# A change to a kernel

A Trainium2 kernel in raw Bass. Each change is traced through the code before it is run; then its result is given, and at the end why.

## The inputs

From the reference program:

~~~python
D_MODEL = 1024
BATCH = 1
SEQ = 512
DEPTH = 2
N_META = 16
EXPAND = 2
D_INNER = EXPAND * D_MODEL
N_A = DEPTH // 2
N_B = DEPTH - N_A
GLA_HEADS = 4
GLA_DK_TOTAL = D_INNER // 2
GLA_HEAD_K = GLA_DK_TOTAL // GLA_HEADS
GLA_HEAD_V = D_INNER // GLA_HEADS
GLA_GATE_RANK = 16
GLA_GATE_NORMALIZER = 16.0
GLA_CHUNK = 16
GLA_IN_COLS = 2 * GLA_DK_TOTAL + D_INNER + GLA_GATE_RANK + D_INNER
FOX_HEADS = 16
FOX_HEAD_DIM = D_INNER // FOX_HEADS
FOX_BLOCK = 128
FOX_IN_COLS = 2 * D_INNER
KV_COLS = 2 * D_INNER + FOX_HEADS
RMS_EPS = 1e-6
NEG_INF = -1e30
kernel_name = "gla_fox_yoco_meta_hybrid"
_drawn_inputs = setup_inputs
def setup_inputs(seed: int = 0) -> dict:
    key = jax.random.key(seed)
    ks = jax.random.split(key, 16)
    f32 = jnp.float32
    nrm = lambda k, shape, scale: jax.random.normal(k, shape, f32) * scale
    return {
        "x": nrm(ks[0], (BATCH, SEQ, D_MODEL), 1.0),
        "meta_tokens": nrm(ks[1], (N_META, D_MODEL), 1.0),
        "norm_g": 1.0 + nrm(ks[2], (DEPTH, D_MODEL), 0.02),
        "gla_w_in": nrm(ks[3], (N_A, D_MODEL, GLA_IN_COLS), D_MODEL ** -0.5),
        "gla_w_gate_up": nrm(ks[4], (N_A, GLA_GATE_RANK, GLA_DK_TOTAL), GLA_GATE_RANK ** -0.5),
        "gla_b_gate": nrm(ks[5], (N_A, GLA_DK_TOTAL), 0.02),
        "gla_head_norm_g": 1.0 + nrm(ks[6], (N_A, GLA_HEAD_V), 0.02),
        "gla_w_out": nrm(ks[7], (N_A, D_INNER, D_MODEL), 0.5 * D_INNER ** -0.5),
        "kv_norm_g": 1.0 + nrm(ks[8], (D_MODEL,), 0.02),
        "fox_w_kv": nrm(ks[9], (D_MODEL, KV_COLS), D_MODEL ** -0.5),
        "fox_b_forget": nrm(ks[10], (FOX_HEADS,), 0.02),
        "fox_w_in": nrm(ks[11], (N_B, D_MODEL, FOX_IN_COLS), D_MODEL ** -0.5),
        "fox_w_out": nrm(ks[12], (N_B, D_INNER, D_MODEL), 0.5 * D_INNER ** -0.5),
        "final_norm_g": 1.0 + nrm(ks[13], (D_MODEL,), 0.02),
    }
def setup_inputs(seed=0):
    import zlib
    import numpy as np
    out = dict(_drawn_inputs(seed))
    spreads = {}
    factors = {'norm_g': 4.274,
     'gla_b_gate': 8.0,
     'gla_head_norm_g': 8.0,
     'kv_norm_g': 8.0,
     'fox_b_forget': 8.0,
     'final_norm_g': 2.746}
    for name, (base, spread) in spreads.items():
        noise = np.random.default_rng([zlib.crc32(name.encode()), seed]).standard_normal(out[name].shape)
        drawn = base * np.exp(spread * noise) if base else spread * noise
        out[name] = __import__('jax').numpy.asarray(drawn.astype(out[name].dtype))
    for name, factor in factors.items():
        out[name] = (out[name] * factor).astype(out[name].dtype)
    return out
~~~

## The kernel

This version passes the check below. Parts that the changes do not touch are left out, as marked.

~~~python
import concourse.bass as bass
from concourse import mybir
from contextlib import ExitStack
F32 = mybir.dt.float32
F32R = mybir.dt.float32r
I32 = mybir.dt.int32
ALU = mybir.AluOpType
ACT = mybir.ActivationFunctionType
AX = mybir.AxisListType
P = 128
D_MODEL = 1024
D_INNER = 2 * D_MODEL
META = 16
SEQ = 512
T = META + SEQ
HALF = T // 2
KT = D_MODEL // P
BLK = 128
NBLK = SEQ // BLK
# ... lines 20 to 23 left out
CT, VT = GLA_DK // P, GLA_DV // P
GLA_Q_SCALE = GLA_DK ** -0.5
GATE_NORM = 16.0
RANK = 16
FOX_HEADS = 16
FOX_Q_SCALE = (D_INNER // FOX_HEADS) ** -0.5
YT = D_INNER // P
# ... lines 31 to 46 left out
A_LAST = 1344
A_ALL = 1360
# ... lines 49 to 55 left out
AF_ALL = 1408
EXPS = ["qd", "kd", "q32", "k32", "q64", "k64", "kb", "qb", "eb", "qm", "km"]
DIFS = ["32", "64", "128", "end"]
MULS = ["qd", "q32", "q64", "qj3", "qj2", "qj1", "qj0", "qc2", "qc1", "qc0", "qm", "kd", "k32", "k64", "kb", "km"]
ROOTS = ["x", "h0", "h1", "h2", "h3", "x2", "first", "second"]
HS = SEQ // 2
WARM = 12
R_HI, R_MID, R_LO, R_ALL = 0, 32, 64, 64 + META
ROOT_AT, CUM_AT = 272, 432
# ... lines 65 to 71 stand in the diff
    more = [f"k{h + 1}", f"q{h + 1}"] if h + 1 < FOX_HEADS else []
    jobs = [f"r{h}"] + more[:1] + more[1:] + [f"a{h}"] + ([f"x{h + 1}"] if more else [])
    return jobs + ([f"v{h + 2}"] if h + 2 < FOX_HEADS else [])
JOBS = (["LOW"] + [j for h in range(GLA_HEADS) for j in gla_jobs(h)] + [f"W{d}" for d in range(KT)]
        + ["k0", "LOWF", "q0", "v0", "x0", "v1"] + [j for h in range(FOX_HEADS) for j in fox_step(h)] + [f"w{d}" for d in range(KT)])
JOB = {j: n for n, j in enumerate(JOBS)}
PLACE, BEFORE = {}, {}
_slots = 0
for _job in JOBS:
    if _job[0] == "A" or _job in ("G00", "G01"):
# ... lines 82 to 84 left out
    elif _job[0] in "XG" or _job in ("LOW", "K00", "LOWF"):
# ... lines 86 to 98 left out
def two(ap):
    return ap.rearrange("p (h n) -> p h n", h=2)
def program(nc, xT, consts, vecs, w_low, w_up, w_all, w_f, out):
    with ExitStack() as c:
        def sb(name, shape, dt=F32, on=c):
            return on.enter_context(nc.sbuf_tensor(name, shape, dt))
        def sem(name):
            return c.enter_context(nc.semaphore(name))
        psum = c.enter_context(nc.psum_tensor("psum", [P, 8 * BANK], F32))
        cst = sb("cst", [P, C_ALL])
        vec = sb("vec", [P, V_ALL])
# ... lines 110 to 114 left out
        y_lo = sb("y_lo", [P, YT, T], F32R)
# ... lines 116 to 119 left out
        rstd = sb("rstd", [P, T])
        rtok = sb("rtok", [P, NBLK + 1])
        f_raw = sb("f_raw", [P, KT, RANK])
        f_w = sb("f_w", [P, KT, 48], F32R)
        zeros = sb("zeros", [P, P])
        with ExitStack() as one:
# ... lines 126 to 130 left out
            s1 = sb("s1", [P, CT, T], F32, one)
            s2 = sb("s2", [P, CT, T], F32, one)
# ... lines 133 to 144 left out
            gv_hi = sb("gv_hi", [P, NBLK + 1, P], F32R, one)
            gv_lo = sb("gv_lo", [P, NBLK + 1, P], F32R, one)
            gsr = sb("gsr", [P, 2, T], F32, one)
            with ExitStack() as two_:
                g_hi = sb("g_hi", [P, A_ALL], F32R, two_)
                g_lo = sb("g_lo", [P, A_ALL], F32R, two_)
            with ExitStack() as two_:
                low_raw = sb("low_raw", [P, KT, RANK], F32, two_)
# ... lines 153 to 181 left out
        glow, glow_b = y[0:RANK, 11, :], y[0:RANK, 8, :]
        up = y[0:RANK, 9:11, :].rearrange("p a n -> p (a n)")[:, 0:D_INNER // 2]
        g_stack = y_lo[0:R_ALL, 12, :]
        up_stack = y_lo[0:R_ALL, 13:15, :].rearrange("p a n -> p (a n)")[:, 0:D_INNER // 2]
# ... lines 186 to 189 left out
        z_lo = y_lo[:, :, 0:SEQ]
# ... lines 191 to 197 left out
        def halves(b, rows=P):
            return psum[0:rows, b * BANK:(b + 2) * BANK].rearrange("p (h n) -> p h n", h=2)[:, :, 0:HALF]
        def slot(job):
            return PLACE[job]
        def joined(b):
            return psum[:, (b + 1) * BANK - BLK:(b + 1) * BANK + T - BLK]
        sums = nc.dram_tensor("sums", (FOX_HEADS, T), F32, kind="Internal").ap()
        x_loaded = [sem(f"x_loaded{k}") for k in range(KT)]
        w_loaded = [sem(f"w_loaded{n}") for n in range(LO_RING)]
        ones_loaded = sem("ones_loaded")
        first_loaded, first_hi, first_lo = (sem(n) for n in ("first_loaded", "first_hi", "first_lo"))
        vec_loaded, low_loaded, cst_loaded, up_loaded, f_loaded, stored = (
            sem(n) for n in ("vec_loaded", "low_loaded", "cst_loaded", "up_loaded", "f_loaded", "stored"))
        hi_made, lo_made = sem("hi_made"), sem("lo_made")
        job_done, half_done, sums_done, score_done, rtok_done, prob_done = (
# ... lines 213 to 224 stand in the diff
        fsq_made, facc_made = sem("fsq_made"), sem("facc_made")
        f_copied, f_sum, f_logit, f_abs, f_exp, f_ln, f_min, f_log, f_cum, cum_done, cum_made, sums_kept, sub_loaded, sub_made, pads = (
            sem(n) for n in ("f_copied", "f_sum", "f_logit", "f_abs", "f_exp", "f_ln", "f_min", "f_log", "f_cum", "cum_done",
                             "cum_made", "sums_kept", "sub_loaded", "sub_made", "pads"))
        kf_made, khi_made, klo_made, qf_made, qhi_made, qlo_made, biased = (
            sem(n) for n in ("kf_made", "khi_made", "klo_made", "qf_made", "qhi_made", "qlo_made", "biased"))
        fvt_made, fvhi_made, fvlo_made, fr_made, fsilu_made = (
            sem(n) for n in ("fvt_made", "fvhi_made", "fvlo_made", "fr_made", "fsilu_made"))
        max_made, prob_made, inv_made, prob_scaled, ahi_made, alo_made, fy_made, zhi_made, zlo_made = (
            sem(n) for n in ("max_made", "prob_made", "inv_made", "prob_scaled", "ahi_made", "alo_made", "fy_made", "zhi_made", "zlo_made"))
        o_made, osq_made, oacc_made, scaled, final_made, tail_done = (
            sem(n) for n in ("o_made", "osq_made", "oacc_made", "scaled", "final_made", "tail_done"))
        def wait_slot(pe, job):
            b = BEFORE[job]
            if b is None:
                return
            kind = b[0]
            if b == "LOW":
                pe.wait_ge(glow_summed, 1)
            elif b == "LOWF":
                pe.wait_ge(f_sum, 1)
# ... lines 246 to 253 stand in the diff
                    pe.wait_ge(k_made, 2 * h + n + 1)
                elif kind == "V":
                    pe.wait_ge(vt_made, 4 * h + n + 1)
                elif kind == "R":
                    pe.wait_ge(r_made, 4 * h + n + 1)
                elif kind == "X":
                    pe.wait_ge(vlo_made, 4 * h + n + 1)
                else:
# ... lines 262 to 288 left out
        def done(eng, job):
            eng.wait_ge(job_done, JOB[job] + 1)
        block = c.enter_context(nc.Block())
        @block.sync
        def _(sp):
            def load(n):
                if n >= LO_RING:
                    wait_chunk_used(sp, n - LO_RING)
                sp.dma_start(raw[:, n % LO_RING, :], w_all[n]).then_inc(w_loaded[n % LO_RING], 16)
            sp.dma_start(vec[:], vecs).then_inc(vec_loaded, 16)
            sp.dma_start(low_raw[:], w_low).then_inc(low_loaded, 16)
            for k in range(KT):
                sp.dma_start(hT[:, k, :], xT[:, k, :]).then_inc(x_loaded[k], 16)
                if k == 0:
                    sp.dma_start(raw[:, 0, 0:CH // 2], w_all[0, :, 0:CH // 2]).then_inc(first_loaded, 16)
# ... lines 304 to 314 stand in the diff
                    sp.wait_ge(biased, NBLK * h)
                else:
                    sp.wait_ge(f_cum, 1)
                    sp.dma_start(sums, fb).then_inc(sums_kept, 16)
                    sp.wait_ge(sums_kept, 16)
                for b in range(NBLK):
                    n = KEYS[b]
                    sp.dma_start(sub[:, SUB_AT[b]:SUB_AT[b] + n], sums[h:h + 1, 0:n].to_broadcast([P, n])).then_inc(sub_loaded, 16)
# ... lines 323 to 325 left out
                if n in spread:
                    spread_sums(spread[n])
                load(n)
            for half in range(2):
                c0 = half * HS
                for d in range(0, KT, 2):
                    sp.wait_ge(final_made, half * KT + d + 2)
                    sp.dma_start(out[:, d:d + 2, c0:c0 + HS], hT[:, d:d + 2, META + c0:META + c0 + HS]).then_inc(stored, 16)
# ... lines 334 to 339 stand in the diff
                for b in range(NBLK):
                    diag = sub[:, SUB_AT[b] + KEYS[b] - BLK:SUB_AT[b] + KEYS[b]]
                    nc.gpsimd.tensor_tensor(diag, diag, above, ALU.add).then_inc(sub_made, 1)
        @block.scalar
        def _(act):
            def split(n):
                if n >= len(CHUNKS):
                    return
# ... lines 348 to 350 left out
                nc.scalar.activation(w_hi[:, n % HI_RING, :], raw[:, n % LO_RING, :], ACT.Copy).then_inc(hi_made, 1)
            def ahead(name):
                split(CHUNK[name] + AHEAD)
            def root(name, n_values, half=None):
                n = ROOTS.index(name)
                act.wait_ge(sums_done, n + 1)
                if n:
                    act.wait_ge(rstd_made, n)
                dst = two(sq[:, 0, :]) if half is None else sq[:, 0, half * HS:half * HS + HS]
                src = halves(4) if half is None else bank(4 + half, 0, HS)
                nc.scalar.activation(dst, src, ACT.Sqrt, scale=1.0 / n_values, bias=eps[:]).then_inc(rooted, 1)
            act.wait_ge(vec_loaded, 16)
            act.wait_ge(low_loaded, 16)
            act.wait_ge(zeroed, 2)
            nc.scalar.activation(rtok[:, 0:1], eps[:], ACT.Sqrt)
            act.wait_ge(zeroed, 3)
            nc.scalar.activation(low_w[:, :, 0:RANK], low_raw[:], ACT.Copy).then_inc(low_hi, 1)
            for k in range(KT):
                act.wait_ge(x_loaded[k], 16)
                nc.scalar.activation(xh[:, k, :], hT[:, k, :], ACT.Copy, scale=vec[:, G_NORM0 + k:G_NORM0 + k + 1]).then_inc(xh_made, 1)
                if k == 0:
                    act.wait_ge(first_loaded, 16)
                    nc.scalar.activation(w_hi[:, 0, 0:CH // 2], raw[:, 0, 0:CH // 2], ACT.Copy).then_inc(first_hi, 1)
                if k == 2:
                    act.wait_ge(w_loaded[0], 16)
                    nc.scalar.activation(w_hi[:, 0, CH // 2:CH], raw[:, 0, CH // 2:CH], ACT.Copy).then_inc(hi_made, 1)
            split(1)
            for k in range(KT):
                if k >= 2:
                    act.wait_ge(added, max(1, k - 2))
                nc.scalar.activation(sq[:, k % 2, :], hT[:, k, :], ACT.Square).then_inc(squared, 1)
            done(act, "LOW")
            nc.scalar.activation(two(glow_b), psum[32:32 + RANK, slot("LOW") * BANK:(slot("LOW") + 2) * BANK].rearrange("p (h n) -> p h n", h=2)[:, :, 0:HALF],
# ... lines 384 to 403 stand in the diff
                act.wait_ge(g_exp, h + 1)
                nc.scalar.activation(s1[:], s1[:], ACT.Ln, bias=1.0).then_inc(g_ln, 1)
            def dif(h, name):
                act.wait_ge(dif_made, h * len(DIFS) + DIFS.index(name) + 1)
            def gla_value(h, v):
                done(act, f"V{h}{v}")
                if 4 * h + v >= 2:
                    done(act, f"X{h}{v - 2}" if v >= 2 else f"X{h - 1}{v + 2}")
                nc.scalar.activation(two(gvt2[v % 2]), halves(slot(f"V{h}{v}")), ACT.Copy).then_inc(vt_made, 1)
            def decays(h):
# ... lines 414 to 416 left out
                nc.scalar.activation(qd[:], s1[:, :, 0:SEQ], ACT.Exp, scale=1 / GATE_NORM).then_inc(exp_made, 1)
                nc.scalar.activation(kd[:], s1[:, :, 0:SEQ], ACT.Exp, scale=-1 / GATE_NORM).then_inc(exp_made, 1)
                dif(h, "64")
                v = s2[:, :, 0:SEQ].rearrange("p t (a h n) -> p t a h n", h=2, n=32)
                nc.scalar.activation(q32[:, 0], v[:, 0, :, 1, :], ACT.Exp, scale=1 / GATE_NORM)
                nc.scalar.activation(q32[:, 1], v[:, 1, :, 1, :], ACT.Exp, scale=1 / GATE_NORM).then_inc(exp_made, 1)
                nc.scalar.activation(k32[:, 0], v[:, 0, :, 0, :], ACT.Exp, scale=-1 / GATE_NORM)
                nc.scalar.activation(k32[:, 1], v[:, 1, :, 0, :], ACT.Exp, scale=-1 / GATE_NORM).then_inc(exp_made, 1)
# ... lines 425 to 427 left out
                v = s1[:, :, 0:SEQ].rearrange("p t (a h n) -> p t a h n", h=2, n=64)
                nc.scalar.activation(q64[:, 0], v[:, 0, :, 1, :], ACT.Exp, scale=1 / GATE_NORM)
                nc.scalar.activation(q64[:, 1], v[:, 1, :, 1, :], ACT.Exp, scale=1 / GATE_NORM).then_inc(exp_made, 1)
                nc.scalar.activation(k64[:, 0], v[:, 0, :, 0, :], ACT.Exp, scale=-1 / GATE_NORM)
                nc.scalar.activation(k64[:, 1], v[:, 1, :, 0, :], ACT.Exp, scale=-1 / GATE_NORM).then_inc(exp_made, 1)
                dif(h, "end")
                nc.scalar.activation(kb[:], s2[:, :, 0:SEQ], ACT.Exp, scale=-1 / GATE_NORM).then_inc(exp_made, 1)
                act.wait_ge(exp_made, h * len(EXPS) + EXPS.index("k64") + 1)
                nc.scalar.activation(s1[:, :, BLK:T], b_[:, :, BLK:T], ACT.Exp, scale=1 / GATE_NORM).then_inc(exp_made, 1)
                nc.scalar.activation(eb[:], b_[:, :, BLK - 1:SEQ:BLK], ACT.Exp, scale=1 / GATE_NORM).then_inc(exp_made, 1)
                nc.scalar.activation(qm[:], b_[:, :, SEQ:T], ACT.Exp, scale=1 / GATE_NORM).then_inc(exp_made, 1)
                nc.scalar.activation(km[:], b_[:, :, SEQ:T], ACT.Exp, scale=-1 / GATE_NORM).then_inc(exp_made, 1)
            def gla_values_hi(h, v):
                n = 4 * h + v
                x = slot(f"X{h}{v}")
                done(act, f"X{h}{v}")
                act.wait_ge(rtok_made, 2)
                if n:
                    done(act, f"A{h}{v - 1}" if v else f"A{h - 1}3")
                if n == 0:
                    act.wait_ge(stack_zeroed, 1)
                for r in (R_HI, R_MID):
                    nc.scalar.activation(gv_hi[r:r + META, NBLK, :], bank(x, 0, P, 0, META), ACT.Copy, scale=rtok[0:META, NBLK:NBLK + 1])
                for b in range(NBLK):
                    i = nc.scalar.activation(gv_hi[:, b, :], bank(x + 1, b * P, (b + 1) * P), ACT.Copy, scale=rtok[:, b:b + 1])
# ... lines 453 to 456 left out
            def gla_square(h, v):
                done(act, f"A{h}{v}")
                if v >= 2:
                    act.wait_ge(hacc_made, 3 * h + v - 1)
                elif h:
                    act.wait_ge(hacc_made, 3 * h)
                    act.wait_ge(rstd_made, h + 1)
                else:
                    act.wait_ge(rstd_made, 1)
                nc.scalar.activation(sq[:, v % 2, :], joined(slot(f"A{h}{v}")), ACT.Square).then_inc(hsq_made, 1)
            def gla_scores_hi(h):
                act.wait_ge(score_done, h + 1)
                if h:
                    done(act, f"A{h - 1}3")
                nc.scalar.activation(g_hi[:, 0:400], bank(4, 0, 400), ACT.Copy).then_inc(ghi_made, 1)
                act.wait_ge(masked, 3 * h + 1)
                nc.scalar.activation(g_hi[:, 400:800], bank(5, 0, 400), ACT.Copy).then_inc(ghi_made, 1)
                act.wait_ge(masked, 3 * h + 2)
                nc.scalar.activation(g_hi[:, 800:1200], bank(6, 0, 400), ACT.Copy).then_inc(ghi_made, 1)
                act.wait_ge(masked, 3 * h + 3)
                nc.scalar.activation(g_hi[:, 1200:1344], bank(7, 0, 144), ACT.Copy).then_inc(ghi_made, 1)
                if h == 0:
                    act.wait_ge(stack_zeroed, 2)
                nc.scalar.activation(g_hi[R_LO:R_ALL, A_LAST:A_ALL], bank(7, 144, 160, 0, META), ACT.Copy)
                nc.scalar.activation(g_hi[R_HI:META, A_LAST:A_ALL], bank(7, 144, 160, 0, META), ACT.Copy).then_inc(ghi_made, 1)
            def y_high(h):
                act.wait_ge(yn_made, 2 * h + 2)
                act.wait_ge(score_done, GLA_HEADS)
                for i in range(4 * h, 4 * h + 4):
                    nc.scalar.activation(y_hi[:, i, :], y[:, i, :], ACT.Copy).then_inc(yhi_made, 1)
            for h in range(GLA_HEADS):
# ... lines 488 to 495 left out
                else:
# ... lines 497 to 502 left out
                    if h == 1:
                        act.wait_ge(f_loaded, 16)
                        act.wait_ge(zeroed, 4)
                        nc.scalar.activation(f_w[:, :, 0:RANK], f_raw[:], ACT.Copy).then_inc(f_hi_made, 1)
# ... lines 507 to 545 left out
            for d in range(KT):
# ... lines 547 to 551 left out
                if d == 0:
                    act.wait_ge(rstd_made, 5)
                nc.scalar.activation(sq[:, d % 2, :], hT[:, d, :], ACT.Square).then_inc(fsq_made, 1)
                nc.scalar.activation(zh[:, d, :], hT[:, d, :], ACT.Copy, scale=vec[:, G_KV + d:G_KV + d + 1]).then_inc(zh_made, 1)
                if d:
                    ahead(f"W{d}b")
                nc.scalar.activation(x2h[:, d, :], hT[:, d, META:T], ACT.Copy, scale=vec[:, G_NORM1 + d:G_NORM1 + d + 1]).then_inc(x2h_made, 1)
            root("x2", D_MODEL)
            H = FOX_HEADS
            def keys_hi(h):
# ... lines 562 to 564 left out
                nc.scalar.activation(fk_hi[:], fkf[:], ACT.Copy).then_inc(khi_made, 1)
            def queries_hi(h):
# ... lines 567 to 569 left out
                nc.scalar.activation(fq_hi[:], fkf[:, 0:SEQ], ACT.Copy).then_inc(qhi_made, 1)
            def fox_value(h):
# ... lines 572 to 576 left out
                nc.scalar.activation(two(fvt), halves(slot(f"v{h}")), ACT.Copy).then_inc(fvt_made, 1)
            def fox_values_hi(h):
# ... lines 579 to 583 left out
                if h == 0:
                    act.wait_ge(stack_zeroed, 3)
# ... lines 586 to 590 left out
            def softmax(h):
                for b in range(NBLK):
# ... lines 593 to 596 left out
                    nc.scalar.activation(v, v, ACT.Exp, scale=-1.0, bias=top[:, b:b + 1], accum_out=tot[:, b:b + 1]).then_inc(prob_made, 1)
# ... lines 598 to 600 left out
            def probs_hi(h):
# ... lines 602 to 604 left out
                nc.scalar.activation(a_hi[:, 0:512], bank(4), ACT.Copy).then_inc(ahi_made, 1)
                nc.scalar.activation(a_hi[:, 512:928], bank(5, 0, 416), ACT.Copy).then_inc(ahi_made, 1)
                if h == 0:
                    act.wait_ge(stack_zeroed, 4)
                nc.scalar.activation(a_hi[R_LO:R_ALL, 1376:1408], bank(5, 416, 448, 0, META), ACT.Copy)
                nc.scalar.activation(a_hi[R_HI:META, 1376:1408], bank(5, 416, 448, 0, META), ACT.Copy).then_inc(ahi_made, 1)
                nc.scalar.activation(a_hi[:, 928:1376], bank(6, 0, 448), ACT.Copy).then_inc(ahi_made, 1)
            def z_high(n0, n1):
                for i in range(n0, n1):
                    act.wait_ge(fy_made, i + 1)
                    nc.scalar.activation(z_hi[:, i, :], y[:, i, 0:SEQ], ACT.Copy).then_inc(zhi_made, 1)
            done(act, "LOWF")
            x = slot("LOWF")
            nc.scalar.activation(two(f_a), psum[32:32 + H, x * BANK:(x + 2) * BANK].rearrange("p (h n) -> p h n", h=2)[:, :, 0:HALF],
                                 ACT.Copy).then_inc(f_copied, 1)
            ahead("k0")
            act.wait_ge(f_logit, 1)
            nc.scalar.activation(f_t, fb, ACT.Abs, bias=vec[0:H, B_F:B_F + 1]).then_inc(f_abs, 1)
# ... lines 623 to 626 left out
            nc.scalar.activation(f_t, f_t, ACT.Ln, bias=1.0).then_inc(f_ln, 1)
# ... lines 628 to 634 left out
            for h in range(H):
# ... lines 636 to 650 left out
                if h == H - 2:
                    done(act, f"k{H - 1}")
# ... lines 653 to 666 left out
            for d in range(KT - 1):
# ... lines 668 to 672 left out
                if d == 0:
                    act.wait_ge(rstd_made, 6)
                nc.scalar.activation(sq[:, d % 2, 0:SEQ], hT[:, d, META:T], ACT.Square).then_inc(osq_made, 1)
                nc.scalar.activation(hT[:, d, META:T], hT[:, d, META:T], ACT.Copy, scale=vec[:, G_FIN + d:G_FIN + d + 1]).then_inc(scaled, 1)
# ... lines 677 to 682 left out
            for half, name in enumerate(ROOTS[-2:]):
# ... lines 684 to 686 left out
                nc.scalar.activation(hT[:, d, cols], hT[:, d, cols], ACT.Copy, scale=vec[:, G_FIN + d:G_FIN + d + 1]).then_inc(scaled, 1)
                root(name, D_MODEL, half)
        @block.vector
        def _(dve):
            def split(n):
# ... lines 692 to 694 left out
                nc.vector.tensor_tensor(w_lo[:, n % LO_RING, :], raw[:, n % LO_RING, :], w_hi[:, n % HI_RING, :].bitcast(F32),
                                        ALU.subtract).then_inc(lo_made, 1)
            def ahead(name):
                split(CHUNK[name] + AHEAD)
            def tt(out, a, b, op, made):
                nc.vector.tensor_tensor(out, a, b, op).then_inc(made, 1)
            def inverse(name, dst):
                n = ROOTS.index(name)
                dve.wait_ge(rooted, n + 1)
                nc.vector.reciprocal(dst, sq[:, 0, :]).then_inc(rstd_made, 1)
            nc.vector.memset(zeros[:], 0.0).then_inc(zeroed, 1)
# ... lines 706 to 712 stand in the diff
            for k in range(KT):
                dve.wait_ge(xh_made, k + 1)
                nc.vector.scalar_tensor_tensor(xl[:, k, :], hT[:, k, :], vec[:, G_NORM0 + k:G_NORM0 + k + 1], xh[:, k, :].bitcast(F32),
                                               op0=ALU.mult, op1=ALU.subtract).then_inc(xl_made, 1)
                if k == 0:
                    dve.wait_ge(first_hi, 1)
                    tt(w_lo[:, 0, 0:CH // 2], raw[:, 0, 0:CH // 2], w_hi[:, 0, 0:CH // 2].bitcast(F32), ALU.subtract, first_lo)
                if k == 2:
                    dve.wait_ge(hi_made, 1)
                    tt(w_lo[:, 0, CH // 2:CH], raw[:, 0, CH // 2:CH], w_hi[:, 0, CH // 2:CH].bitcast(F32), ALU.subtract, lo_made)
            split(1)
            for k in range(1, KT):
                dve.wait_ge(squared, k + 1)
                if k == 1:
                    tt(acc[:], sq[:, 0, :], sq[:, 1, :], ALU.add, added)
# ... lines 728 to 753 stand in the diff
                tt(s2[:], s2[:], s1[:], ALU.subtract, g_log)
                dve.wait_ge(g_log, h + 1)
                for t in range(CT):
                    nc.vector.tensor_tensor_scan(b_[:, t, :], reset, s2[:, t, :], 0.0, ALU.mult, ALU.add).then_inc(g_cum, 1)
            def minus_at(out, width, mid):
                v = b_[:, :, 0:SEQ].rearrange("p t (a n) -> p t a n", n=width)
                ref = v[:, :, :, mid:mid + 1].to_broadcast([P, CT, SEQ // width, width])
                tt(out[:, :, 0:SEQ].rearrange("p t (a n) -> p t a n", n=width), v, ref, ALU.subtract, dif_made)
            def exped(h, name):
                dve.wait_ge(exp_made, h * len(EXPS) + EXPS.index(name) + 1)
            def decays(h):
                dve.wait_ge(g_cum, 2 * h + 2)
                if h:
                    gla_key(h, 0)
                minus_at(s1, 32, 15)
                minus_at(s2, 64, 31)
# ... lines 770 to 772 left out
                minus_at(s1, 128, 63)
                exped(h, "k32")
                minus_at(s2, 128, 127)
            def muls_q(h):
                dve.wait_ge(q_made, 2 * h + 2)
                exped(h, "qd")
                tt(qd[:], qd[:], q[:, :, 0:SEQ], ALU.mult, mul_made)
                exped(h, "q32")
                v = q[:, :, 0:SEQ].rearrange("p t (a h n) -> p t a h n", h=2, n=32)
                nc.vector.tensor_tensor(q32[:, 0], q32[:, 0], v[:, 0, :, 1, :], ALU.mult)
                tt(q32[:, 1], q32[:, 1], v[:, 1, :, 1, :], ALU.mult, mul_made)
                exped(h, "q64")
                v = q[:, :, 0:SEQ].rearrange("p t (a h n) -> p t a h n", h=2, n=64)
                nc.vector.tensor_tensor(q64[:, 0], q64[:, 0], v[:, 0, :, 1, :], ALU.mult)
                tt(q64[:, 1], q64[:, 1], v[:, 1, :, 1, :], ALU.mult, mul_made)
# ... lines 788 to 790 left out
                for j in (3, 2, 1, 0):
                    t0, w = span(j + 1)
                    tt(qj[:, :, QJ_AT[j]:QJ_AT[j] + w], s1[:, :, t0:t0 + w], q[:, :, t0:t0 + w], ALU.mult, mul_made)
                for j in (2, 1, 0):
                    w = OFF_W[j + 1]
                    before = MULS.index("qj3" if j == 2 else f"qc{j + 1}")
                    dve.wait_ge(mul_made, h * len(MULS) + max(before, MULS.index(f"qj{j + 1}")) + 1)
                    tt(qj[:, :, QJ_AT[j] + BLK:QJ_AT[j] + BLK + w], qj[:, :, QJ_AT[j + 1]:QJ_AT[j + 1] + w],
                       eb[:, :, j + 1:j + 2].to_broadcast([P, CT, w]), ALU.mult, mul_made)
                exped(h, "qm")
                tt(qm[:], qm[:], q[:, :, SEQ:T], ALU.mult, mul_made)
            def muls_k(h):
                dve.wait_ge(k_made, 2 * h + 2)
                exped(h, "km")
                tt(kd[:], kd[:], k_[:, :, 0:SEQ], ALU.mult, mul_made)
                v = k_[:, :, 0:SEQ].rearrange("p t (a h n) -> p t a h n", h=2, n=32)
                nc.vector.tensor_tensor(k32[:, 0], k32[:, 0], v[:, 0, :, 0, :], ALU.mult)
                tt(k32[:, 1], k32[:, 1], v[:, 1, :, 0, :], ALU.mult, mul_made)
                v = k_[:, :, 0:SEQ].rearrange("p t (a h n) -> p t a h n", h=2, n=64)
                nc.vector.tensor_tensor(k64[:, 0], k64[:, 0], v[:, 0, :, 0, :], ALU.mult)
                tt(k64[:, 1], k64[:, 1], v[:, 1, :, 0, :], ALU.mult, mul_made)
                tt(kb[:], kb[:], k_[:, :, 0:SEQ], ALU.mult, mul_made)
                tt(km[:], km[:], k_[:, :, SEQ:T], ALU.mult, mul_made)
            def gla_query(h, t):
                done(dve, f"Q{h}{t}")
                nc.vector.scalar_tensor_tensor(two(q[:, t, :]), halves(slot(f"Q{h}{t}")), GLA_Q_SCALE, two(rstd[:]),
                                               op0=ALU.mult, op1=ALU.mult).then_inc(q_made, 1)
            def gla_key(h, t):
                done(dve, f"K{h}{t}")
                tt(two(k_[:, t, :]), halves(slot(f"K{h}{t}")), two(rstd[:]), ALU.mult, k_made)
            def gla_gate(h, v):
                done(dve, f"R{h}{v}")
# ... lines 823 to 825 left out
                tt(two(gsr[:, v % 2, :]), halves(slot(f"R{h}{v}")), two(rstd[:]), ALU.mult, r_made)
            def gla_values_lo(h, v):
                x = slot(f"X{h}{v}")
                dve.wait_ge(vhi_made, 4 * h + v + 1)
                nc.vector.scalar_tensor_tensor(gv_hi[R_LO:R_ALL, NBLK, :], bank(x, 0, P, 0, META), rtok[0:META, NBLK:NBLK + 1],
                                               gv_hi[0:META, NBLK, :].bitcast(F32), op0=ALU.mult, op1=ALU.subtract)
                for b in range(NBLK):
                    i = nc.vector.scalar_tensor_tensor(gv_lo[:, b, :], bank(x + 1, b * P, (b + 1) * P), rtok[:, b:b + 1],
                                                       gv_hi[:, b, :].bitcast(F32), op0=ALU.mult, op1=ALU.subtract)
# ... lines 835 to 842 left out
            def gla_scores_lo(h):
                if h:
                    done(dve, f"A{h - 1}3")
                for n, (src, c0, c1, rows) in enumerate(((bank(4, 0, 400), 0, 400, P), (bank(5, 0, 400), 400, 800, P),
                                                         (bank(6, 0, 400), 800, 1200, P), (bank(7, 0, 144), 1200, 1344, P),
                                                         (bank(7, 144, 160, 0, META), A_LAST, A_ALL, META))):
                    dve.wait_ge(ghi_made, 5 * h + max(n + 1, 5 if n == 3 else 0))
                    lo = g_lo[:, c0:c1] if rows == P else g_hi[R_MID:R_MID + META, c0:c1]
                    tt(lo, src, g_hi[0:rows, c0:c1].bitcast(F32), ALU.subtract, glo_made)
            def gla_out(h, v):
# ... lines 853 to 855 left out
                nc.vector.scalar_tensor_tensor(y[:, n, :], joined(slot(f"A{h}{v}")), vec[:, G_HEAD + v:G_HEAD + v + 1], gsr[:, v % 2, :],
                                               op0=ALU.mult, op1=ALU.mult).then_inc(y_made, 1)
                if v == 1:
                    dve.wait_ge(sums_done, h + 1)
                    tt(acc[:], sq[:, 0, :], sq[:, 1, :], ALU.add, hacc_made)
                elif v > 1:
                    dve.wait_ge(hacc_made, 3 * h + v - 1)
                    tt(acc[:], acc[:], sq[:, v % 2, :], ALU.add, hacc_made)
            def head_norm(h):
                inverse(f"h{h}", acc[:])
                dve.wait_ge(rstd_made, h + 2)
                dve.wait_ge(y_made, 4 * h + 4)
                for i in (4 * h, 4 * h + 2):
                    tt(y[:, i:i + 2, :], y[:, i:i + 2, :], acc[:].rearrange("p (a n) -> p a n", a=1).to_broadcast([P, 2, T]), ALU.mult, yn_made)
            def y_low(h):
                for i in range(4 * h, 4 * h + 4):
                    dve.wait_ge(yhi_made, i + 1)
# ... lines 873 to 894 stand in the diff
                gate_sums(h)
                if h:
                    ahead(f"K{h}0")
                decays(h)
                if h:
                    ahead(f"K{h}1")
                muls_q(h)
                ahead(f"V{h}0")
# ... lines 903 to 939 left out
            dve.wait_ge(f_hi_made, 1)
            tt(f_w[:, :, 32:48], f_raw[:], f_w[:, :, 0:RANK].bitcast(F32), ALU.subtract, f_lo_made)
            for d in range(KT):
                if d:
                    ahead(f"W{d}a")
                done(dve, f"W{d}")
                tt(two(hT[:, d, :]), halves(slot(f"W{d}")), two(hT[:, d, :]), ALU.add, h_made)
                dve.wait_ge(fsq_made, d + 1)
                if d == 1:
                    dve.wait_ge(sums_done, 5)
                    tt(acc[:], sq[:, 0, :], sq[:, 1, :], ALU.add, facc_made)
                elif d > 1:
                    dve.wait_ge(facc_made, d - 1)
                    tt(acc[:], acc[:], sq[:, d % 2, :], ALU.add, facc_made)
                dve.wait_ge(zh_made, d + 1)
                dve.wait_ge(h_made, d + 1)
                nc.vector.scalar_tensor_tensor(zl[:, d, :], hT[:, d, :], vec[:, G_KV + d:G_KV + d + 1], zh[:, d, :].bitcast(F32),
                                               op0=ALU.mult, op1=ALU.subtract).then_inc(zl_made, 1)
# ... lines 958 to 960 left out
                nc.vector.scalar_tensor_tensor(x2l[:, d, :], hT[:, d, META:T], vec[:, G_NORM1 + d:G_NORM1 + d + 1], x2h[:, d, :].bitcast(F32),
                                               op0=ALU.mult, op1=ALU.subtract).then_inc(x2l_made, 1)
            H = FOX_HEADS
            nc.vector.memset(fv_hi[0:R_ALL, NBLK, :].bitcast(F32), 0.0).then_inc(stack_zeroed, 1)
            nc.vector.memset(a_hi[0:R_ALL, AF_AT[NBLK]:AF_ALL].bitcast(F32), 0.0).then_inc(stack_zeroed, 1)
            inverse("x2", rstd[:])
# ... lines 967 to 976 left out
            def fox_query(h):
# ... lines 978 to 980 left out
                nc.vector.scalar_tensor_tensor(fkf[:, 0:SEQ], bank(slot(f"q{h}")), FOX_Q_SCALE, rstd[:, META:T],
                                               op0=ALU.mult, op1=ALU.mult).then_inc(qf_made, 1)
# ... lines 983 to 997 left out
            def subtract_sums(h, b):
# ... lines 999 to 1006 left out
                nc.vector.scalar_tensor_tensor(o, off, cum_t[:, b, h:h + 1], scores(b), op0=ALU.subtract, op1=ALU.subtract).then_inc(biased, 1)
# ... lines 1008 to 1021 left out
            def scale_probs(h):
                for b in range(NBLK):
# ... lines 1024 to 1030 left out
                    nc.vector.tensor_scalar(v, v, inv[:, b:b + 1], None, ALU.mult).then_inc(prob_scaled, 1)
# ... lines 1032 to 1052 left out
            dve.wait_ge(rstd_made, 6)
# ... lines 1054 to 1062 left out
            nc.vector.tensor_scalar(fb, fb, vec[0:H, B_F:B_F + 1], 0.0, ALU.add, ALU.min).then_inc(f_min, 1)
# ... lines 1064 to 1070 left out
            nc.vector.tensor_tensor_scan(fb, ones[0:H, 0:1].to_broadcast([H, T]), f_t, 0.0, ALU.mult, ALU.add).then_inc(f_cum, 1)
# ... lines 1072 to 1140 left out
            def last_inverse(half):
                n = ROOTS.index("first") + half
                dve.wait_ge(rooted, n + 1)
                cols = slice(half * HS, half * HS + HS)
                nc.vector.reciprocal(rstd[:, cols], sq[:, 0, cols]).then_inc(rstd_made, 1)
                dve.wait_ge(rstd_made, n + 1)
# ... lines 1147 to 1162 left out
        def _(pe):
# ... lines 1164 to 1179 left out
            def strip(job, x, before=None):
                w = weights(job)
                wait_slot(pe, job)
                project(whole(job), w, x, range(KT), 0, KT - 1, before).then_inc(job_done, 1)
            def strip_late(job, x):
                w = weights(job)
                wait_slot(pe, job)
                project([(bank(slot(job)), 0, SEQ)], w, x, range(KT), 0, KT - 1).then_inc(job_done, 1)
# ... lines 1188 to 1211 left out
            x1 = (xh[:], xl[:])
            def gate_logits(h, t):
# ... lines 1214 to 1216 left out
                for n in range(2):
                    i = nc.tensor.matmul(halves(slot(job))[:, n, :], up_stack[:, c0:c0 + P], g_stack[:, n * HALF:(n + 1) * HALF], start=True, stop=True)
                i.then_inc(job_done, 1)
            def gla_scores(h):
                pe.wait_ge(mul_made, (h + 1) * len(MULS))
                pe.wait_ge(rooted, h + 1)
# ... lines 1223 to 1254 left out
            def gla_attend(h, v):
# ... lines 1256 to 1259 left out
                x = slot(job)
                vs, gs = (gv_hi, gv_lo), (g_hi, g_lo)
# ... lines 1262 to 1269 left out
                nc.tensor.matmul(bank(x + 1, 384, 400), gv_hi[0:R_ALL, NBLK, :], g_hi[0:R_ALL, A_LAST:A_ALL], start=False, stop=True).then_inc(job_done, 1)
            pe.wait_ge(zeroed, 1)
            for n in range(WARM):
                nc.tensor.matmul(bank(2, 0, P), zeros[:], zeros[:], start=True, stop=True)
            pe.wait_ge(low_lo, 1)
            w = [m[:, 0, :].rearrange("p (k n) -> p k n", n=P) for m in (w_hi, w_lo)]
            for k in range(KT):
                pe.wait_ge(xl_made, k + 1)
                i = low_rank("LOW", low_w[:], x1, k)
# ... lines 1279 to 1281 left out
                    pe.wait_ge(first_lo, 1)
                if k == KT // 2:
                    pe.wait_ge(lo_made, 1)
                i = project(whole("Q00"), w, x1, range(k, k + 1), 0, KT - 1)
            i.then_inc(job_done, 1)
            def sum_input(k):
                if k == KT - 1:
                    pe.wait_ge(ones_loaded, 16)
# ... lines 1290 to 1304 stand in the diff
                transposed(f"X{h}{v}", gvt2[v % 2])
            for h in range(GLA_HEADS):
                if h:
                    strip(f"Q{h}0", x1)
                    gate_logits(h, 1)
                    pe.wait_ge(hacc_made, 3 * h)
# ... lines 1311 to 1325 stand in the diff
                strip(f"V{h}1", x1)
                strip(f"R{h}1", x1)
                gla_scores(h)
                strip(f"V{h}2", x1)
                gla_attend(h, 0)
                gla_transposed(h, 1)
                strip(f"R{h}2", x1)
                gla_attend(h, 1)
                gla_transposed(h, 2)
                strip(f"V{h}3", x1)
                gla_attend(h, 2)
                gla_transposed(h, 3)
                strip(f"R{h}3", x1)
# ... lines 1339 to 1341 left out
            ys = (y_hi[:], y_lo[:])
# ... lines 1343 to 1369 left out
            pe.wait_ge(f_lo_made, 1)
# ... lines 1371 to 1376 left out
            strip("v0", xk)
            pe.wait_ge(rstd_made, 6)
# ... lines 1379 to 1390 left out
            strip("v1", xk, sums_by_token)
# ... lines 1392 to 1486 left out
def kernel(x, meta_tokens, norm_g, gla_w_in, gla_w_gate_up, gla_b_gate, gla_head_norm_g, gla_w_out, kv_norm_g,
# ... lines 1488 to 1495 left out
    def strip(w, c0, n=P):
        return w[:, c0:c0 + n].reshape(KT, P, n).transpose(1, 0, 2).reshape(P, KT * n)
# ... lines 1498 to 1516 left out
    vec = np.zeros((P, V_ALL), np.float32)
# ... lines 1518 to 1549 left out
~~~

## The check

Each version is built for the chip and then run in the instruction-level simulator with its race detector on. The run must end, and the outputs must be finite and agree with the reference within bounds. A version can fail by a data race, a semaphore race, a deadlock, NaN or inf, wrong values, a read of memory that it has not written, or a refusal by the build. The simulator fills memory that was never written with NaN and refuses most reads of bytes that still belong to an earlier tile. The race detector takes semaphore waits and drains, with what follows from them, as order. Queue order serves between TensorE's matmuls and transposes, except in the row-tile case below; on another engine it does not order a compute instruction's write after an earlier compute instruction's read, whatever the distance. It also counts as data races, when nothing orders them, two engines on one PSUM bank and 32-partition quadrant, reads included; two matmuls from different row tiles of one tiling mode into one bank and quadrant; and two Pool instructions in which different Q7 cores both read or both write the same 16 partitions, the cores being counted from each operand's start partition. A wait on an engine's compute instruction covers its earlier compute instructions. Most reads of SBUF or PSUM bytes last written under another tensor's name are refused, padding included.

## Change 1, to the kernel above

~~~diff
--- before.py
+++ after.py
@@ -65,7 +65,7 @@
 def gla_strips(h):
     return [f"Q{h}0", f"Q{h}1", f"K{h}0", f"K{h}1", f"V{h}0", f"R{h}0", f"V{h}1", f"R{h}1", f"V{h}2", f"R{h}2", f"V{h}3", f"R{h}3"]
 def gla_jobs(h):
-    first = ["Q00", "Q01", "G00", "K00", "G01"] if h == 0 else [f"Q{h}0", f"G{h}1", f"Q{h}1", f"K{h}0"]
+    first = ["Q00", "Q01", "K00", "G00", "G01"] if h == 0 else [f"Q{h}0", f"G{h}1", f"Q{h}1", f"K{h}0"]
     return (first + [f"K{h}1", f"V{h}0", f"R{h}0", f"X{h}0", f"V{h}1", f"R{h}1", f"V{h}2", f"A{h}0", f"X{h}1", f"R{h}2",
                      f"A{h}1", f"X{h}2", f"V{h}3", f"A{h}2", f"X{h}3", f"R{h}3", f"A{h}3"] + ([f"G{h + 1}0"] if h + 1 < GLA_HEADS else []))
 def fox_step(h):
@@ -213,12 +213,12 @@
             sem(n) for n in ("job_done", "half_done", "sums_done", "score_done", "rtok_done", "prob_done"))
         xh_made, xl_made, squared, added, rooted, rstd_made, rtok_made = (
             sem(n) for n in ("xh_made", "xl_made", "squared", "added", "rooted", "rstd_made", "rtok_made"))
-        low_hi, low_lo, f_hi_made, f_lo_made, zeroed, stack_zeroed, g_stack_zeroed, glow_copied, glow_summed, glow_made, glow_hi, glow_lo, up_hi, up_lo = (
-            sem(n) for n in ("low_hi", "low_lo", "f_hi_made", "f_lo_made", "zeroed", "stack_zeroed", "g_stack_zeroed", "glow_copied", "glow_summed", "glow_made", "glow_hi", "glow_lo", "up_hi", "up_lo"))
+        low_hi, low_lo, f_hi_made, f_lo_made, zeroed, stack_zeroed, g_stack_zeroed, glow_copied, glow_summed, glow_hi, glow_lo, up_hi, up_lo = (
+            sem(n) for n in ("low_hi", "low_lo", "f_hi_made", "f_lo_made", "zeroed", "stack_zeroed", "g_stack_zeroed", "glow_copied", "glow_summed", "glow_hi", "glow_lo", "up_hi", "up_lo"))
         q_made, k_made, vt_made, r_made, silu_made, vhi_made, vlo_made = (
             sem(n) for n in ("q_made", "k_made", "vt_made", "r_made", "silu_made", "vhi_made", "vlo_made"))
-        g_abs, g_exp, g_ln, g_min, g_log, g_cum, dif_made, exp_made, mul_made = (
-            sem(n) for n in ("g_abs", "g_exp", "g_ln", "g_min", "g_log", "g_cum", "dif_made", "exp_made", "mul_made"))
+        g_read, g_abs, g_exp, g_ln, g_min, g_log, g_cum, dif_made, exp_made, mul_made = (
+            sem(n) for n in ("g_read", "g_abs", "g_exp", "g_ln", "g_min", "g_log", "g_cum", "dif_made", "exp_made", "mul_made"))
         masked, ghi_made, glo_made, hsq_made, hacc_made, y_made, yn_made, yhi_made, ylo_made = (
             sem(n) for n in ("masked", "ghi_made", "glo_made", "hsq_made", "hacc_made", "y_made", "yn_made", "yhi_made", "ylo_made"))
         h_made, zh_made, zl_made, x2h_made, x2l_made = (sem(n) for n in ("h_made", "zh_made", "zl_made", "x2h_made", "x2l_made"))
@@ -246,8 +246,7 @@
             elif kind in "GQKVRXA":
                 h, n = int(b[1]), int(b[2])
                 if kind == "G":
-                    pe.wait_ge(g_abs, 2 * h + n + 1)
-                    pe.wait_ge(g_min, 2 * h + n + 1)
+                    pe.wait_ge(g_read, 2 * h + n + 1)
                 elif kind == "Q":
                     pe.wait_ge(q_made, 2 * h + n + 1)
                 elif kind == "K":
@@ -304,11 +303,11 @@
                 if k == 2:
                     sp.dma_start(raw[:, 0, CH // 2:CH], w_all[0, :, CH // 2:CH]).then_inc(w_loaded[0], 16)
             load(1)
+            sp.dma_start(up, w_up).then_inc(up_loaded, 16)
             sp.dma_start(ones, consts[:, C_ONES:C_ALL]).then_inc(ones_loaded, 16)
             load(2)
             sp.dma_start(cst[:, 0:C_ONES], consts[:, 0:C_ONES]).then_inc(cst_loaded, 16)
             load(3)
-            sp.dma_start(up, w_up).then_inc(up_loaded, 16)
             sp.dma_start(f_raw[:], w_f).then_inc(f_loaded, 16)
             def spread_sums(h):
                 if h:
@@ -334,6 +333,13 @@
             sp.wait_ge(stored, 16 * KT)
         @block.gpsimd
         def _(pool):
+            nc.gpsimd.memset(y_lo[0:R_ALL, 12:15, :].bitcast(F32), 0.0).then_inc(g_stack_zeroed, 1)
+            pool.wait_ge(up_loaded, 16)
+            pool.wait_ge(g_stack_zeroed, 1)
+            for r in (R_HI, R_MID):
+                nc.gpsimd.tensor_copy(up_stack[r:r + RANK, :], up).then_inc(up_hi, 1)
+            pool.wait_ge(up_hi, 1)
+            nc.gpsimd.tensor_tensor(up_stack[R_LO:R_LO + RANK, :], up, up_stack[R_HI:R_HI + RANK, :].bitcast(F32), ALU.subtract).then_inc(up_lo, 1)
             pool.wait_ge(cst_loaded, 16)
             for h in range(FOX_HEADS):
                 pool.wait_ge(sub_loaded, 16 * NBLK * (h + 1))
@@ -384,20 +390,17 @@
                                  ACT.Copy).then_inc(glow_copied, 1)
             split(2)
             act.wait_ge(zeroed, 2)
-            act.wait_ge(up_loaded, 16)
+            root("x", D_MODEL)
+            act.wait_ge(glow_summed, 1)
             act.wait_ge(g_stack_zeroed, 1)
-            for r in (R_HI, R_MID):
-                nc.scalar.activation(up_stack[r:r + RANK, :], up, ACT.Copy).then_inc(up_hi, 1)
-            root("x", D_MODEL)
-            act.wait_ge(glow_made, 1)
             for r in (R_HI, R_LO):
                 nc.scalar.activation(g_stack[r:r + RANK, :], glow, ACT.Copy).then_inc(glow_hi, 1)
             def gate_abs(h, t):
-                done(act, f"G{h}{t}")
+                act.wait_ge(g_read, 2 * h + t + 1)
                 if h:
                     act.wait_ge(mul_made, (h - 1) * len(MULS) + MULS.index("qj0") + 1)
                 col = B_GATE + h * CT + t
-                nc.scalar.activation(two(s1[:, t, :]), halves(slot(f"G{h}{t}")), ACT.Abs, bias=vec[:, col:col + 1]).then_inc(g_abs, 1)
+                nc.scalar.activation(s1[:, t, :], s2[:, t, :], ACT.Abs, bias=vec[:, col:col + 1]).then_inc(g_abs, 1)
             def gate_log(h):
                 act.wait_ge(g_abs, 2 * h + 2)
                 nc.scalar.activation(s1[:], s1[:], ACT.Exp, scale=-1.0).then_inc(g_exp, 1)
@@ -706,7 +709,6 @@
             nc.vector.memset(eps[:], EPS).then_inc(zeroed, 1)
             nc.vector.memset(low_w[:].rearrange("p k n -> p (k n)").bitcast(F32), 0.0).then_inc(zeroed, 1)
             nc.vector.memset(f_w[:].rearrange("p k n -> p (k n)").bitcast(F32), 0.0).then_inc(zeroed, 1)
-            nc.vector.memset(y_lo[0:R_ALL, 12:15, :].bitcast(F32), 0.0).then_inc(g_stack_zeroed, 1)
             dve.wait_ge(low_hi, 1)
             tt(low_w[:, :, 32:48], low_raw[:], low_w[:, :, 0:RANK].bitcast(F32), ALU.subtract, low_lo)
             dve.wait_ge(vec_loaded, 16)
@@ -728,26 +730,20 @@
                 else:
                     dve.wait_ge(added, k - 1)
                     tt(acc[:], acc[:], sq[:, k % 2, :], ALU.add, added)
+            dve.wait_ge(glow_copied, 1)
+            tt(two(glow), halves(slot("LOW"), RANK), two(glow_b), ALU.add, glow_summed)
             split(2)
-            nc.vector.memset(gv_hi[0:R_ALL, NBLK, :].bitcast(F32), 0.0).then_inc(stack_zeroed, 1)
-            dve.wait_ge(glow_copied, 1)
-            nc.vector.memset(g_hi[0:R_ALL, A_LAST:A_ALL].bitcast(F32), 0.0).then_inc(stack_zeroed, 1)
-            tt(two(glow), halves(slot("LOW"), RANK), two(glow_b), ALU.add, glow_summed)
-            dve.wait_ge(up_hi, 1)
-            tt(up_stack[R_LO:R_LO + RANK, :], up, up_stack[R_HI:R_HI + RANK, :].bitcast(F32), ALU.subtract, up_lo)
             inverse("x", rstd[:])
             dve.wait_ge(rstd_made, 1)
-            dve.wait_ge(glow_summed, 1)
-            tt(glow, glow, rstd[0:RANK, :], ALU.mult, glow_made)
-            dve.wait_ge(glow_made, 1)
-            dve.wait_ge(glow_hi, 1)
-            tt(g_stack[R_MID:R_MID + RANK, :], glow, g_stack[R_HI:R_HI + RANK, :].bitcast(F32), ALU.subtract, glow_lo)
+            def gate_read(h, t):
+                done(dve, f"G{h}{t}")
+                if h:
+                    dve.wait_ge(exp_made, h * len(EXPS))
+                tt(two(s2[:, t, :]), halves(slot(f"G{h}{t}")), two(rstd[:]), ALU.mult, g_read)
             def gate_min(h, t):
                 dve.wait_ge(g_abs, 2 * h + t + 1)
-                if h:
-                    dve.wait_ge(exp_made, h * len(EXPS))
                 col = B_GATE + h * CT + t
-                nc.vector.tensor_scalar(two(s2[:, t, :]), halves(slot(f"G{h}{t}")), vec[:, col:col + 1], 0.0, ALU.add, ALU.min).then_inc(g_min, 1)
+                nc.vector.tensor_scalar(s2[:, t, :], s2[:, t, :], vec[:, col:col + 1], 0.0, ALU.add, ALU.min).then_inc(g_min, 1)
             def gate_sums(h):
                 dve.wait_ge(g_ln, h + 1)
                 dve.wait_ge(g_min, 2 * h + 2)
@@ -873,22 +869,31 @@
                     tt(y_lo[:, i, :], y[:, i, :], y_hi[:, i, :].bitcast(F32), ALU.subtract, ylo_made)
             for h in range(GLA_HEADS):
                 if h == 0:
+                    gla_query(0, 0)
+                    dve.wait_ge(glow_hi, 1)
+                    dve.wait_ge(glow_summed, 1)
+                    tt(g_stack[R_MID:R_MID + RANK, :], glow, g_stack[R_HI:R_HI + RANK, :].bitcast(F32), ALU.subtract, glow_lo)
                     ahead("Q00")
-                    gla_query(0, 0)
+                    gate_read(0, 0)
+                    gla_query(0, 1)
+                    gate_read(0, 1)
                     ahead("Q01")
-                    gla_query(0, 1)
                     gate_min(0, 0)
                     gla_key(0, 0)
                     ahead("K00")
                     gate_min(0, 1)
+                    nc.vector.memset(gv_hi[0:R_ALL, NBLK, :].bitcast(F32), 0.0).then_inc(stack_zeroed, 1)
+                    nc.vector.memset(g_hi[0:R_ALL, A_LAST:A_ALL].bitcast(F32), 0.0).then_inc(stack_zeroed, 1)
                     dve.wait_ge(cst_loaded, 16)
                     gla_key(0, 1)
                 else:
+                    gate_read(h, 0)
+                    ahead(f"Q{h}0")
                     gate_min(h, 0)
-                    ahead(f"Q{h}0")
                     gla_query(h, 0)
+                    gate_read(h, 1)
+                    ahead(f"Q{h}1")
                     gate_min(h, 1)
-                    ahead(f"Q{h}1")
                     gla_query(h, 1)
                 if h == 0:
                     ahead("K01")
@@ -1290,15 +1295,15 @@
                     pe.wait_ge(added, KT - 1)
                     sum_squares("x")
             strip("Q01", x1, sum_input)
-            def first_gate(k):
-                if k == 7:
+            def first_gates(k):
+                if k == 1:
                     pe.wait_ge(glow_hi, 2)
                     pe.wait_ge(glow_lo, 1)
                     pe.wait_ge(up_hi, 2)
                     pe.wait_ge(up_lo, 1)
+                    pe.wait_ge(rooted, 1)
                     gate_logits(0, 0)
-            def second_gate(k):
-                if k == 2:
+                if k == 4:
                     gate_logits(0, 1)
             def gla_transposed(h, v):
                 pe.wait_ge(vt_made, 4 * h + v + 1)
@@ -1311,15 +1316,14 @@
                     pe.wait_ge(glo_made, 5 * h)
                     sum_squares(f"h{h - 1}")
                     strip(f"Q{h}1", x1)
-                strip(f"K{h}0", x1, None if h else first_gate)
-                strip(f"K{h}1", x1, None if h else second_gate)
+                strip(f"K{h}0", x1)
+                strip(f"K{h}1", x1, None if h else first_gates)
                 strip(f"V{h}0", x1)
                 if h == 0:
                     pe.wait_ge(cst_loaded, 16)
                     pe.wait_ge(k_made, 1)
                     pe.wait_ge(rstd_made, 1)
-                    pe.wait_ge(g_abs, 2)
-                    pe.wait_ge(g_min, 2)
+                    pe.wait_ge(g_read, 2)
                     rstd_by_token()
                 strip(f"R{h}0", x1)
                 gla_transposed(h, 0)
~~~

### Trace

1. Hunks in order.
- `gla_jobs`: for head 0, K00 moves ahead of G00 in JOBS. This touches JOB numbers.
- Semaphores: `glow_made` goes and `g_read` comes, so the total is unchanged.
- `wait_slot`, kind G: `g_abs` and `g_min` become `g_read`.
- SP: the `up` load moves earlier.
- Pool: it takes the zeroing of y_lo rows 12-14 and the three writes of `up_stack`.
- ACT: up copies go; `root("x")` comes first; glow copies wait `glow_summed`; `gate_abs` reads s2, not PSUM.
- DVE: memset of y_lo goes; `glow_summed` moves up; the rstd multiply of glow goes; `gate_read` is new; `gate_min` works in place on s2.
- DVE head loop: reordered, and the gv_hi and g_hi memsets move here.
- PE: both gate jobs now sit inside K01, at k=1 and k=4; `rstd_by_token` waits `g_read` 2.

2. Does the job count still match PE order? PE issues LOW, Q00, Q01, then `strip(f"K{h}0", x1)` whole. K01 calls `first_gates`: G00 before k=1, G01 before k=4, and K01's own increment comes last. JOBS reads LOW, Q00, Q01, K00, G00, G01, K01. Each `done` therefore names the right increment. For h≥1 the order is untouched. This closes.

3. Do the places shift? K00 shares its printed branch with LOW, X and the later G jobs; G00 and G01 share A's branch. The swap does not reorder jobs within either branch. The assignments at 82-84 and 86-98 are left out, so exact banks cannot be written down.

4. Can bank 4, where `root("x")` reads `halves(4)`, meet G00? The old order came through `glow_made`, which followed rstd. The new code has `pe.wait_ge(rooted, 1)` ahead of `gate_logits(0, 0)`, so ACT's read has completed. This closes wherever G00 lies.

5. Pool chain. The memset covers partitions 0-79, which is cores 0-4. The copy to r=32 is done by core 0 into 32-47, which core 2 zeroed. Is that a core conflict? `pool.wait_ge(g_stack_zeroed, 1)` stands between them, and this is a wait on the memset's completion. The two copies both read `up` at partition 0 with core 0. The subtract reads `up` and the R_HI rows at start 0, and writes 64-79 with core 0. It waits `up_hi` 1, the R_HI copy, which is the only copy it reads.

6. The later `diag` instructions use core 4 on partitions 64-79 and core 2 on 32-47. Are the early writes ordered before them? PE waits `up_hi` 2 and `up_lo` 1 before G00. The head's work, then the forget sums, `f_cum`, `sums_kept` and `sub_loaded` follow from that, and Pool waits `sub_loaded` 64 first. This closes.

7. Pool legality. All operands are in SBUF. Both inputs of the subtract start at partition 0. The output is F32R and the memset goes through a bitcast to F32. `up` comes from y, and Pool waits `up_loaded` 16. The copy writes F32R as ACT's did, so the high part takes the same dtype; the subtract reads it back as F32. The Trainium skill does not say how Pool rounds to that dtype. Were hi left unrounded, only precision would suffer.

8. g_stack. ACT waits `glow_summed` 1 and `g_stack_zeroed` 1, then writes rows 0-15 and 64-79. DVE waits `glow_hi` 1 and writes rows 32-47; Pool's zero precedes that through ACT's wait. PE waits `glow_hi` 2 and `glow_lo` 1, so gaps 16-31 and 48-63 hold zeros written under y_lo. The up stack likewise. This closes.

9. Values. Formerly glow was scaled by rstd per token before the up matmul. Now `gate_read` multiplies the product by `two(rstd[:])`, per token along the free axis. The matmul is linear over rank and the bias is added later (Abs bias, then min's add), so the logits agree. rstd keeps the "x" value until `inverse("x2", rstd[:])`, after the GLA heads.

10. s2 traffic at head 0: `gate_read(0, 0)` makes `g_read` 1, ACT's Abs reads s2 after it, and `gate_min` waits `g_abs` 1 before the in-place write. RAW on DVE's own write follows through ACT. Head 1: `gate_read` waits `exp_made` 11, so km and earlier exps, including those from s2, are complete. Head 3 waits 33. Does ACT overwrite s1 early? The `qj0` wait is kept. PSUM for G is now read by DVE alone, so `g_read` suffices for the slot; `gate_read` has one PSUM input.

11. Deadlock at head 0. PE needs `added` 7 for the sum in Q01. DVE adds, then waits `glow_copied`; ACT makes that after LOW, before root. K00's slot follows LOW and waits `glow_summed`, which needs nothing later. DVE then runs split(2), inverse, `gla_query(0,0)` and glow_lo, then `ahead("Q00")`, before it waits for G00.

12. K01 must start for G00 to finish. Would its slot need `q_made` 2, which comes only after `gate_read(0, 0)`? With K00 in the other branch, the rotation holds Q00, Q01, K01. Two slots give Q00 as predecessor, hence `q_made` 1, already made; one slot would give Q01 and a cycle. The rotation's line is left out, but in h≥1 code `gla_query(h,0)` and the next strip already pair as alternation would. The new order in the diff moves `gla_query(0, 0)` ahead, which matches K01 replacing Q00.

13. Weights for K01: DVE's `ahead("Q00")` comes before `gate_read(0, 0)`. ACT's place for the same split stands in left-out lines 488-502. The old version needed it before Abs of G01, since G01 was in K01; whether it precedes Abs of G00 is not shown.

14. After K01: at k=4, G01 waits at most `g_read` 1, which DVE makes unaided after G00. V00 needs `q_made` 2, made between the two reads. `rstd_by_token` waits `k_made` 1; `gate_min(0, 0)` before it needs only Abs on s2. All move forward.

15. Head h≥1: DVE does read 0, min 0, query 0, read 1, min 1, query 1, while PE does Qh0, Gh1, then Qh1. Gh1 may wait `g_read` 2h+1, already made. ACT's Abs now needs DVE at `gate_read(h, 0)`; DVE formerly stood at `gate_min` there. What DVE awaits just before is in left-out lines 903-939, so no cycle is shown.

16. Moved memsets. `stack_zeroed` still reaches 1 with gv_hi and 2 with g_hi. `glow_copied` was waited earlier on DVE, so LOW's users of the overlaid space are past. ACT waits 1 and 2 before writing those rows. This closes.

17. Weighing. No printed line gives a race, stale read or wrong value. The riskiest new access is `gate_read`'s write of s2, closed by `dve.wait_ge(exp_made, h * len(EXPS))` and by the `g_read` and `g_abs` waits. Pool's cross-quadrant writes are closed by `g_stack_zeroed` and `up_hi`. What remains is a possible cycle through ACT's unseen order. The forecast is a pass.

Verdict before the run: it passes the check (chance of passing: 82 in 100).

### Result

The version passed the check.

## Why change 1 passed

A near version failed with a data race:

~~~text
RaceCondition: Single-core race (core 0)
READ(rstd) without proper synchronization with prior op WRITE(rstd) which is DVE instruction #26, but this READ is only synchronized with DVE instructions through #23.
Prior Instruction I-2247 : DVE Reciprocal wait:S[rooted]>=1 out=[dt.float32@rstd_set:[[528, 128], [1, 528]]] in=[dt.float32@sq_set:[[1056, 128], [1, 528]]]  update:S[rstd_made]++1
[cut]
~~~

From that version to this one:

~~~diff
--- before.py
+++ after.py
@@ -735,10 +735,9 @@
             split(2)
             inverse("x", rstd[:])
+            dve.wait_ge(rstd_made, 1)
             def gate_read(h, t):
                 done(dve, f"G{h}{t}")
                 if h:
                     dve.wait_ge(exp_made, h * len(EXPS))
-                else:
-                    dve.wait_ge(rstd_made, 1)
                 tt(two(s2[:, t, :]), halves(slot(f"G{h}{t}")), two(rstd[:]), ALU.mult, g_read)
             def gate_min(h, t):
~~~

The place most easily broken is DVE's read of its own reciprocal. `inverse("x", rstd[:])` writes `rstd` and increments `rstd_made`. The next reader on that queue is `gla_query(0, 0)`, whose second tensor operand is `two(rstd[:])`, and it comes before any `gate_read`. Its `done(dve, ...)` waits for PE's Q00, which says nothing about the reciprocal.

The line that keeps this right is `dve.wait_ge(rstd_made, 1)`, directly after `inverse`. It covers `gla_query(0, 0)`, `gate_read` and every later DVE reader of this value.

The near version held that wait inside `gate_read`, under `else`. Its message names I-2247, the DVE Reciprocal with `update:S[rstd_made]++1`, as write #26. The read was synchronized only through #23. The reading instruction is cut off; likely it is `gla_query(0, 0)`, the first reader, which stood ahead of the wait.

The deciding rule is that a DVE read of an earlier DVE write needs a wait or an explicit drain, since queue position alone does not serve. The message shows it. The Trainium skill's VectorE page says the same of the chip: DRAIN does not make a same-engine read-after-write safe. The near version on a chip is not run.

The trace in hindsight. The forecast was right, but its reasons passed over the main risk. Step 11 lists `inverse` and then `gla_query(0,0)` on DVE without asking what orders the read of `rstd`; step 9 treats only its value. Step 17 instead calls `gate_read`'s write of s2 the riskiest access.

Steps 3 and 12 to 15 rested on left-out lines: the slot rotation, ACT's splits and the waits before head h's reads. The result settles for the simulator that no deadlock arises there and that step 7's Pool rounding stays within bounds. The exact banks stay unknown.

To carry over. When a removed or reordered DVE instruction changes which one first reads a value that DVE has just written, check that the producer's semaphore is waited before that new first reader, not only inside a later helper.
